# A change to a kernel

A Trainium2 kernel in raw Bass. Each change is traced through the code before it is run; then its result is given, and at the end why.

## The inputs

From the reference program:

~~~python
D_MODEL = 1024
BATCH = 1
SEQ = 512
DEPTH = 1
N_META = 16
BLOCK_Q = 128
RMS_EPS = 1e-6
MLA_HEADS = 16
MLA_Q_RANK = 256
MLA_KV_RANK = 128
MLA_NOPE_DIM = 64
MLA_ROPE_DIM = 32
MLA_V_DIM = 64
MLA_WIDTH = MLA_HEADS * MLA_V_DIM
MLA_SCALE = 1.0 / math.sqrt(MLA_NOPE_DIM + MLA_ROPE_DIM)
ROPE_THETA = 10000.0
FOX_HEADS = 16
FOX_HEAD_DIM = 64
FOX_WIDTH = FOX_HEADS * FOX_HEAD_DIM
FOX_SCALE = 1.0 / math.sqrt(FOX_HEAD_DIM)
IN_SPLITS = (MLA_Q_RANK, MLA_KV_RANK, MLA_ROPE_DIM, MLA_WIDTH,
             FOX_WIDTH, FOX_WIDTH, FOX_WIDTH, FOX_HEADS, FOX_WIDTH,
             D_MODEL, D_MODEL)
IN_WIDTH = sum(IN_SPLITS)
DEPTH_2 = 2
EPS = 1e-6
CONV_WIDTH = 3
A_HEADS = 8
A_HEAD_DIM = 64
A_WIDTH = A_HEADS * A_HEAD_DIM
POOL_WINDOWS = (2, 4, 8, 16)
B_GROUPS = len(POOL_WINDOWS)
B_GROUP_DIM = 128
B_WIDTH = B_GROUPS * B_GROUP_DIM
EVEN_IN = 3 * A_WIDTH + B_WIDTH
EVEN_MIX = A_WIDTH + B_WIDTH
CHUNK = 128
C_HEADS = 8
C_HEAD_DIM = 128
C_WIDTH = C_HEADS * C_HEAD_DIM
def setup_inputs(seed=0):
    out = dict(first_inputs(seed))
    for name, value in second_inputs(seed + 1).items():
        if name != "x":
            out[name + "_2"] = value
    return out
def setup_inputs(seed=0):
    import zlib
    import numpy as np
    out = dict(_drawn_inputs(seed))
    spreads = {}
    factors = {'sgu_norm_2': 4.754, 'b_spatial_2': 3.314, 'b_conv_ffn_2': 6.063}
    for name, (base, spread) in spreads.items():
        noise = np.random.default_rng([zlib.crc32(name.encode()), seed]).standard_normal(out[name].shape)
        drawn = base * np.exp(spread * noise) if base else spread * noise
        out[name] = __import__('jax').numpy.asarray(drawn.astype(out[name].dtype))
    for name, factor in factors.items():
        out[name] = (out[name] * factor).astype(out[name].dtype)
    return out
~~~

## The kernel

This version passes the check below. Parts that the changes do not touch are left out, as marked.

~~~python
from contextlib import ExitStack
import math
import numpy as np
import concourse.bass as bass
from concourse import mybir
F32 = mybir.dt.float32
F32R = mybir.dt.float32r
BF16 = mybir.dt.bfloat16
ACT = mybir.ActivationFunctionType
ALU = mybir.AluOpType
AX = mybir.AxisListType
P = 128
D = 1024
KT = D // P
SEQ = 512
# ... lines 16 to 19 left out
EPS = 1e-6
# ... lines 21 to 26 left out
MLA_SCALE = 1.0 / math.sqrt(NOPE + ROPE)
# ... lines 28 to 39 left out
W_GA = W_ZF + D
W_GB = W_GA + D
# ... lines 42 to 48 stand in the diff
    "pro_act": ("f1", "f2", "f3", "sq1", "kpe", "sq2", "forget", "sd1", "rb1", "hi1", "hi2", "sq3", "sd2",
        "rb2", "hi3"),
# ... lines 51 to 54 left out
SEVEN = ("p1", "p4", "p3", "p2", "p6", "p5", "p7")
OF_LAST = (1, 2)
ORDER = ([(PLAIN, p) for p in (0, 3, 4, 5, 6)] + [(f, p) for f in range(PLAIN + 1, FT) for p in range(7)]
# ... lines 58 to 68 stand in the diff
VEC_ROWS = (("pre_g", 8), ("q_g", 2), ("kv_g", 1), ("post_g", 8), ("mix_g", 16), ("ffn_g", 16),
            ("pool_scale", 4), ("sgu_g", 8), ("conv_a", 12), ("final_g", 8))
# ... lines 71 to 109 left out
def hybrid_blocks_kernel(nc, a, rope_t, consts, out):
    forget_dram = nc.dram_tensor("forget_rows", [HEADS, 2, LEN], F32, kind="Internal").ap()
    with ExitStack() as ctx:
# ... lines 113 to 115 left out
        def sem(name):
            if name not in sems:
                sems[name] = ctx.enter_context(nc.semaphore(name))
            return sems[name]
        ps = ctx.enter_context(nc.psum_tensor("ps", [P, 8 * 512], F32))
        def bank(b, lo=0, hi=512, rows=slice(0, P)):
            return ps[rows, b * 512 + lo:b * 512 + hi]
# ... lines 123 to 125 left out
        wsp = sb("w_split", [P, 2, 2, UNIT], F32R)
# ... lines 127 to 198 left out
        gpad, at = view(tmp, rest, 2, 516)
        cnv, at = view(tmp, at, 2, SEQ)
        hid, at = view(tmp, at, 1, SEQ)
        rbc_ffn, at = view(tmp, at, 1, SEQ)
# ... lines 203 to 228 left out
        def ffn_vec(layer, row, f):
            c = N_VEC + layer * FFN_ROWS + row * FT + f
            return vec[:, c:c + 1] if isinstance(f, int) else vec[:, bass.ds(c, 1)]
        def idx(i):
            return i if isinstance(i, int) else bass.ds(i, 1)
        def loop(eng, n, body):
            body(0, True, n == 1)
            if n > 3:
                with eng.Fori(1, n - 1) as i:
# ... lines 238 to 244 left out
        def w_load(sp, c, parts, i=0, k=0):
            if c >= 2 or k:
                sp.wait_ge(sem("w_lo"), num(c, i, k) - 1)
# ... lines 248 to 270 left out
        def w_hi(act, c, i=0, k=0, kind=None):
            if c >= len(KINDS):
                return
            kind = kind or KINDS[c]
            half = k // 2
            act.wait_ge(sem(f"w_load{c % 2}"), 32 * (c // 2 + 1) + (i * (32 * half) if k else 0))
            if c >= 2:
                act.wait_ge(sem("w_used"), num(c, i, k) - 1)
            pieces = split_pairs(kind, raw[:, c % 2, :], wsp[:, c % 2, HI, :])
            for n, (src, dst) in enumerate(pieces):
                ins = act.copy(dst, src)
            ins.then_inc(sem("w_hi"), 1)
        def w_lo(eng, c, i=0, k=0, kind=None, cuts=1):
            if c >= len(KINDS):
                return
            kind = kind or KINDS[c]
            eng.wait_ge(sem("w_hi"), num(c, i, k) + 1)
            src = split_pairs(kind, raw[:, c % 2, :], wsp[:, c % 2, HI, :])
            dst = split_pairs(kind, raw[:, c % 2, :], wsp[:, c % 2, LO, :])
            n = UNIT // cuts
            for (r, hi), (_, lo) in zip(src, dst):
                if kind == "full" and cuts > 1:
                    for at_ in range(0, UNIT, n):
                        ins = eng.tensor_tensor(lo[:, at_:at_ + n], r[:, at_:at_ + n], hi[:, at_:at_ + n], ALU.subtract)
                else:
                    ins = eng.tensor_tensor(lo, r, hi, ALU.subtract)
            ins.then_inc(sem("w_lo"), 1)
        CUTS = 4
        def w_ready(pe, c, i=0, k=0):
            pe.wait_ge(sem("w_lo"), num(c, i, k) + 1)
# ... lines 301 to 311 left out
        def product_low_last(pe, out_ap, c, moving, ks, start, ready, stop=False):
# ... lines 313 to 321 left out
        def product(pe, out_ap, c, moving, ks=range(KT), start=True, stop=True, n0=0, ready=None):
            last = None
            total = [(k, ws, ms) for k in ks for ws, ms in PASSES]
            for n, (k, ws, ms) in enumerate(total):
                if ready and n % len(PASSES) == 0:
                    ready(k)
                last = pe.matmul(out_ap, w_tile(c, ws, k - n0), moving(k, ms),
                                 start=start and n == 0, stop=stop and n == len(total) - 1,
                                 skip_group_check=True)
            return last
# ... lines 332 to 394 left out
        def act_prologue(act):
# ... lines 396 to 430 left out
            act.activation(fe, fe, ACT.Exp, scale=-1.0).then_inc(sem("pro_act"), 1)
            act.wait_ge(sem("pro_act"), PRO_STEP["pro_act"].index("f2") + 1)
            act.activation(fe, fe, ACT.Ln, bias=1.0).then_inc(sem("pro_act"), 1)
# ... lines 434 to 441 left out
            act.wait_ge(sem("w_used"), PRO + 3)
# ... lines 443 to 447 left out
            act.activation(cqd, bank(6, 0, NQ), ACT.Sqrt, scale=1.0 / (Q_RANK * MLA_SCALE ** 2),
                           bias=EPS / MLA_SCALE ** 2).then_inc(sem("pro_act"), 1)
# ... lines 450 to 454 left out
            act.wait_ge(sem("w_used"), PRO + 4)
# ... lines 456 to 460 left out
            act.activation(sd, bank(7, 0, 5), ACT.Sqrt, scale=1.0 / KV_RANK, bias=EPS).then_inc(sem("pro_act"), 1)
# ... lines 462 to 514 left out
            dve.wait_ge(sem("w_used"), PRO + 1)
# ... lines 516 to 583 left out
        def pe_prologue(pe):
# ... lines 585 to 617 left out
            pe.wait_ge(sem("w_hi"), PRO + 1)
# ... lines 619 to 625 left out
            halves(PRO, (0, 1), (6, 7), 96, (2,)).then_inc(sem("w_used"), 1)
            w_ready(pe, PRO + 1)
            product(pe, bank(2), PRO + 1, u_real).then_inc(sem("w_used"), 1)
            vectors()
            w_ready(pe, PRO + 2)
            product(pe, bank(3), PRO + 2, u_real).then_inc(sem("w_used"), 1)
# ... lines 632 to 640 left out
            halves(PRO + 3, (4, 5), range(3, KT)).then_inc(sem("w_used"), 1)
# ... lines 642 to 765 left out
                ins.then_inc(sem("w_used"), 1)
        def mla_units(s, c):
            return (c + 1, c, c + 2) if isinstance(s, int) and s == 0 else (c, c + 1, c + 2)
        def products_mla(pe, s, c, kk=0, i=0):
# ... lines 770 to 797 left out
                mla_q(pe, 0, qkv, 0).then_inc(sem("w_used" if later else "qn_done"), 1)
# ... lines 799 to 806 left out
            def z(b, c, ks):
                if ks[0] == 0 and later and b == 2:
                    pe.wait_ge(sem("w_hi"), num(c, i, kk) + 1)
# ... lines 810 to 820 left out
                    ins.then_inc(sem("w_used"), 1)
# ... lines 822 to 873 left out
                    ins.then_inc(sem("w_used"), 1)
# ... lines 875 to 888 left out
                    ins.then_inc(sem("w_used"), 1)
# ... lines 890 to 945 left out
        def act_z(act, tile, b, c, kk=0, i=0):
            act.wait_ge(sem("w_used"), num(c, i, kk) + 1)
            z = bank(b) if isinstance(tile, int) else bank(b).rearrange("p (a n) -> p a n", a=1)
            act.activation(big[:, idx(tile), :], z, ACT.Copy, scale=0.5).then_inc(sem("z_read"), 1)
# ... lines 950 to 986 left out
        def old_scores_done(eng, s):
            if not (isinstance(s, int) and s < 2):
                eng.wait_ge(sem("scores"), 8 * s - 8)
# ... lines 990 to 992 left out
                    act.wait_ge(sem("w_used"), num(c, i, kk) + 1)
            else:
                act.wait_ge(sem("w_used"), num(c, i, kk) + 1)
# ... lines 996 to 1012 left out
                    act.wait_ge(sem("w_used"), num(c + 1, i, kk) + 1)
# ... lines 1014 to 1019 left out
            act.wait_ge(sem("w_used"), num(c + 2, i, kk) + 1)
# ... lines 1021 to 1032 left out
                    act.wait_ge(sem("w_used"), num(mla_units(s, c)[0], i, kk) + 1)
# ... lines 1034 to 1211 left out
        def gate(eng, pr):
            eng.wait_ge(sem("z_silu"), pr + 1)
            eng.wait_ge(sem("o_summed"), 2 * pr + 2)
            z = big[:, idx(pr), :]
            o = o_sum[:, 0, :] if isinstance(pr, int) else o_sum
            eng.tensor_tensor(z, o, z, ALU.mult).then_inc(sem("gated"), 1)
# ... lines 1218 to 1227 left out
        def rope_low(eng, s, par, hh):
            eng.wait_ge(sem("rope_hi"), s + 1)
            rows = pe_rows(hh)
            q = q_t[2 * par + hh][rows]
            eng.tensor_tensor(q[:, LO, :], rot[rows, 0, :], q[:, HI, :], ALU.subtract).then_inc(sem("rope_lo"), 1)
# ... lines 1233 to 1321 left out
        def pool_rows(pool, g, par):
            pool.wait_ge(sem("scores"), 8 * (g + PAIRS - 1))
            if isinstance(g, int):
                pool.wait_ge(sem("pm_copied"), 8 * (g + PAIRS - 1))
                pool.wait_ge(sem("w_lo"), C8 + 3 * g + 1)
# ... lines 1327 to 1355 left out
        def pool_step(pool, s, attn, gemm, par, c, kk=0, i=0, nxt=None):
            pr = s - 1
            if isinstance(s, int) and s == 0:
                w_lo(pool, c + 2)
                pool.wait_ge(sem("w_lo"), c + 3)
# ... lines 1361 to 1444 left out
        def pe_mix(pe):
            def body(n, first, last):
                for j in range(2 if first else 0, 4):
# ... lines 1448 to 1451 left out
                    if j < 2:
                        moving = u_real
                    else:
                        moving = lambda k, part, j=j: o_r[:, 8 * (j - 2) + k, part, :]
                    ready = (lambda k: pe.wait_ge(sem("o_lo"), 8 * (j - 2) + k + 1)) if first else None
                    product(pe, bank(j), c, moving, ready=ready).then_inc(sem("w_used"), 1)
# ... lines 1458 to 1467 left out
                    act.wait_ge(sem("w_used"), MIX + j + 1 + 4 * n)
# ... lines 1469 to 1477 left out
                act.wait_ge(sem("w_used"), MIX + 3 + 4 * n)
                w_hi(act, MIX + 4, n, 4, "full")
                act.wait_ge(sem("w_used"), MIX + 4 + 4 * n)
# ... lines 1481 to 1490 left out
        def dve_mix(dve):
# ... lines 1492 to 1496 left out
            dve.wait_ge(sem("w_lo"), MIX + 4)
# ... lines 1498 to 1505 left out
                    dve.wait_ge(sem("w_used"), MIX + j + 3 + 4 * n)
# ... lines 1507 to 1545 left out
            units(1, range(0, 8), 0).then_inc(sem("w_used"), 1)
            pe_final_early(pe)
            units(0, range(8, 16), 1)
            units(0, range(16, FT), 2).then_inc(sem("w_used"), 1)
# ... lines 1550 to 1554 left out
            units(1, range(19, FT), 2).then_inc(sem("w_used"), 1)
            pe_final_half(pe, 1)
        def pe_residual(pe, name, moving, ready, tag, banks_read, order=range(KT)):
# ... lines 1558 to 1560 left out
            def woven():
# ... lines 1562 to 1567 left out
                        ins.then_inc(sem("w_used"), 1)
                    elif k >= KT - 4:
                        product(pe, bank(1), c0 + 1, moving, (k - KT + 4,), start=k == KT - 4, stop=False)
                product(pe, bank(1), c0 + 1, moving, range(3, KT), start=False).then_inc(sem("w_used"), 1)
            def body(i, first, last):
# ... lines 1573 to 1575 left out
                for j in range(2):
# ... lines 1577 to 1584 left out
                            .then_inc(sem("w_used"), 1)
                    else:
                        k0 = 0
                        for m, ks in enumerate(DOWN):
                            c = c0 + 3 * j + m
                            w_ready(pe, c, i, 6)
                            product(pe, bank(j), c, moving, range(k0, k0 + ks), start=m == 0, stop=m == 2, n0=k0,
                                    ready=ready if first and j == 0 else None) \
                                .then_inc(sem("w_used"), 1)
                            k0 += ks
            loop(pe, KT // 2, body)
        def load_residual(sp, name, dram, after_first=None):
# ... lines 1597 to 1616 left out
        def act_residual(act, name, gain, tag):
            c0, per = FIRST[name], res_units(name)
            def body(i, first, last):
                for j in range(2):
                    if tag == "down1" and last and j == 1:
                        act.wait_ge(sem("w_used"), LAST + 1)
# ... lines 1623 to 1627 left out
                        act.wait_ge(sem("w_used"), num(c, i, 2 * per) + 1)
# ... lines 1629 to 1636 left out
                    if gain:
                        hn = h[:, idx(n), :]
                        dst = next_u(tag, n, HI)
                        act.activation(dst, hn, ACT.Copy, scale=vcol(*gain_at(gain, n))).then_inc(sem("hs_hi"), 1)
# ... lines 1641 to 1659 left out
                    dve.wait_ge(sem("w_used"), num(c0 + per * j + per - 1, i, 2 * per) + 1)
# ... lines 1661 to 1709 left out
        def act_stats(act, tag, bc=True, tok=False):
            act.wait_ge(sem("summed"), norms_done(tag))
            if tok:
                act.activation(sstok, bank(6, 0, NQ), ACT.Sqrt, scale=1.0 / D, bias=EPS).then_inc(sem("rms_tok"), 1)
            if bc:
                act.activation(norm_row(tag), bank(7), ACT.Sqrt, scale=1.0 / D, bias=EPS).then_inc(sem("rms"), 1)
# ... lines 1716 to 1733 left out
        def pe_out(pe):
            for n in range(KT):
# ... lines 1736 to 1738 left out
                if n < KT - 1:
                    product(pe, bank(n % 4), OUT + n, u_real,
                            ready=(lambda k: pe.wait_ge(sem("mr_lo"), k + 1)) if n == 0 else None) \
                        .then_inc(sem("w_used"), 1)
                else:
                    product(pe, bank(n % 4), OUT + n, u_real, range(KT - 1), stop=False)
                    pe_token_sums(pe, "out", 6, False)
                    product(pe, bank(n % 4), OUT + n, u_real, (KT - 1,), start=False).then_inc(sem("w_used"), 1)
# ... lines 1747 to 1765 left out
        def act_out(act):
            act.activation(rtok[:, 0:1], ones[:, 0:1], ACT.Sqrt)
            for n in range(KT):
                act.wait_ge(sem("w_used"), OUT + n + 1)
# ... lines 1770 to 1779 left out
            act.activation(sstok, bank(6, 0, NQ), ACT.Sqrt, scale=1.0 / D, bias=EPS).then_inc(sem("rms"), 1)
# ... lines 1781 to 1789 left out
        def dve_out(dve):
# ... lines 1791 to 1801 left out
            def scale(n):
# ... lines 1803 to 1835 left out
        def pe_even(pe):
# ... lines 1837 to 1845 left out
            def low(k):
                h_ready(pe, "e")(k)
# ... lines 1848 to 1851 left out
                        ins.then_inc(sem("w_used"), 1)
# ... lines 1853 to 1865 left out
            pe.wait_ge(sem("w_hi"), EZ + 3)
# ... lines 1867 to 1877 left out
            ins.then_inc(sem("w_used"), 1)
            w_ready(pe, EZ + 3)
            product(pe, bank(3), EZ + 3, u_real).then_inc(sem("w_used"), 1)
            for g in range(GROUPS):
                for j in range(3):
# ... lines 1883 to 1888 left out
                    product(pe, bank(4 + j), conv_unit(g) + j, u_real).then_inc(sem("w_used"), 1)
# ... lines 1890 to 1897 left out
        def act_even(act):
            units = iter(range(EZ + 2, EZ + 4 * GROUPS + 3))
            def hi():
                w_hi(act, next(units))
# ... lines 1902 to 1904 left out
            def first_tap(g):
                act.wait_ge(sem("e_read"), 3 * g + 2)
                act.activation(ecv[:, 0, :], cpad[:, 0, 0:SEQ], ACT.Copy, scale=vcol("conv_a", g)) \
# ... lines 1908 to 1913 left out
            act.activation(sstok, bank(6, 0, NQ), ACT.Sqrt, scale=1.0 / D, bias=EPS).then_inc(sem("rms"), 1)
# ... lines 1915 to 1933 left out
            for q in range(GROUPS):
# ... lines 1935 to 1937 left out
                    act.wait_ge(sem("w_used"), POOL + 1)
                act.activation(mix_r[:, GROUPS + q, HI, :], bank(q), ACT.Copy, scale=vcol("pool_scale", q)) \
# ... lines 1940 to 1949 left out
        def dve_even(dve):
# ... lines 1951 to 1961 left out
            def lo():
                w_lo(dve, next(units))
            def pool_sums(g):
                dve.wait_ge(sem("w_used"), EZ + g + 1)
# ... lines 1966 to 1987 left out
                dve.wait_ge(sem("w_used"), conv_unit(g) + 1)
# ... lines 1989 to 1993 left out
                dve.wait_ge(sem("w_used"), conv_unit(g) + 2)
                dve.tensor_tensor(cv, bank(5), cv, ALU.mult).then_inc(sem("e_read"), 1)
            def conv_taps(g):
                dve.wait_ge(sem("e_t0"), g + 1)
                for tap in (1, 2):
                    link(dve.scalar_tensor_tensor(out=ecv[:, 0, :], in0=cpad[:, 0, tap:tap + SEQ],
                                                  scalar=vcol("conv_a", 4 * tap + g), in1=ecv[:, 0, :],
                                                  op0=ALU.mult, op1=ALU.add))
            def conv_third(g):
                dve.wait_ge(sem("w_used"), conv_unit(g) + 3)
# ... lines 2004 to 2059 left out
        XS = {kind: (xs_u, xs_b, xs_t)[n // 4 + n // 6][:, (n, n, n, n, n - 4, n - 4, 0)[n]] for n, kind in enumerate(X_ORDER)}
        X_STEPS = KT + len(X_ORDER)
        R_BANK, T_BANK, Q_BANK, CONV_BANK = 4, 6, 7, 2
        def pair_of(fs, pos):
# ... lines 2064 to 2070 stand in the diff
            q = QUARTERS.index(name)
            if gs % 2 == PLAIN % 2:
# ... lines 2073 to 2079 stand in the diff
        def summed_to(layer, i, gs, which):
            return num(2 * (N_PAIR * layer + gs - PLAIN) + SUMMED.index(which) + 1, i, 8)
# ... lines 2082 to 2087 left out
        def per_tile(layer, i, fs, back=0):
            return num(FT * layer + fs + 1 - back, i, 4)
        def used(layer, i, fs, pos):
            return num(N_PROD * layer + NTH[fs, pos] + 1, i, 28)
        def loaded(eng, layer, i, gs):
            eng.wait_ge(sem(f"pair_load{gs % 2}"), num(64 * (N_PAIR // 2 * layer + (gs - PLAIN) // 2 + 1), i, 128))
        def low_split(eng, layer, i, fs, pos):
            mine = [a_ for a_ in ORDER if (a_[1] in POOL_LO) == (pos in POOL_LO)]
            per = sum((p in POOL_LO) == (pos in POOL_LO) for p in range(7))
            eng.wait_ge(sem("s_lo_pool" if pos in POOL_LO else "s_lo"),
                        num(len(mine) * layer + mine.index((fs, pos)) + 1, i, 4 * per))
# ... lines 2099 to 2108 stand in the diff
            t = FIRST["ffn", layer]
            gate, up = a["w_ffn_gate_2"][layer], a["w_ffn_up_2"][layer]
            col = gs * P if isinstance(i, int) else sp.snap(i * (4 * P) + gs * P)
            for name in ("u1", "g1", "u2", "g2"):
# ... lines 2113 to 2119 left out
                elif gs % 2 != PLAIN % 2 and name in ("u1", "u2"):
                    sp.wait_ge(sem("w_lo"), t + 2 * PLAIN - (1 if name == "u1" else 0))
# ... lines 2122 to 2126 left out
        def load_ffn(sp, layer):
            c0 = FIRST[("ffn", layer)]
            for f in range(PLAIN):
                for j in range(2):
# ... lines 2131 to 2140 stand in the diff
            sp.wait_ge(sem("fourth_sum"), added_to(layer, 0, FT - 1))
            low_split(sp, layer, 0, FT - 1, 4)
# ... lines 2143 to 2147 left out
        def pe_seventh(pe, layer, i, fs, pos):
            kind, gs = SEVEN[pos], pair_of(fs, pos)
            low_split(pe, layer, i, fs, pos)
            if isinstance(i, int) and gs == PLAIN:
                pe.wait_ge(sem("x_dve"), X_STEPS * layer + KT + X_ORDER.index(kind) + 1)
            if kind == "p1":
                out_ = bank(R_BANK + gs % 2, 0, HT)
                if not (isinstance(i, int) and gs < PLAIN + 2):
                    pe.wait_ge(sem("ffn_a_done"), per_tile(layer, i, gs, 2))
            elif kind == "p2":
                out_ = bank(T_BANK, 0, HT)
                if not (isinstance(i, int) and gs == PLAIN):
                    pe.wait_ge(sem("combined"), combined(layer, i, gs - 1, "gate_left"))
            elif kind == "p5":
                out_ = bank(Q_BANK, 0, HT)
                if not (isinstance(i, int) and gs == PLAIN):
                    pe.wait_ge(sem("combined"), combined(layer, i, gs - 1, "gate_right"))
            elif kind in ("p4", "p3"):
                out_ = bank(R_BANK + gs % 2, 0, HT) if kind == "p4" else bank(Q_BANK, 0, HT)
                pe.wait_ge(sem("combined"), combined(layer, i, gs, "up_right"))
            else:
                out_ = bank(R_BANK + gs % 2, 0, HT)
                pe.wait_ge(sem("snap"), snapped(layer, i, gs, {"p6": 1, "p7": 2}[kind]))
            for kk in range(4):
                for n, (ws, ms) in enumerate(PASSES):
                    ins = pe.matmul(out_, split_slot(layer, fs, pos, ws)[:, kk * P:(kk + 1) * P], XS[kind][:, kk, ms, :],
                                    start=kind in ("p1", "p2", "p5") and kk == 0 and n == 0, stop=kk == 3 and n == 2,
                                    skip_group_check=True)
            ins.then_inc(sem("s_used"), 1)
        def pe_ffn(pe, layer, tag):
            c0 = FIRST[("ffn", layer)]
            def moving(k, part):
                return u_ffn[:, k, part, :]
            for j in range(2 * PLAIN):
                if j == 2:
                    pe.wait_ge(sem("w_hi"), c0 + 3)
                    product_low_last(pe, bank(2), c0 + 2, moving, range(KT), True, lambda: w_ready(pe, c0 + 2), True) \
                        .then_inc(sem("w_used"), 1)
                    continue
# ... lines 2187 to 2193 stand in the diff
            def period(i, fs):
                for pos in range(7):
                    if (fs, pos) in NTH:
                        pe_seventh(pe, layer, i, fs, pos)
            periods(pe, period)
        def act_seventh(act, layer, i, fs, pos):
            kind, gs = SEVEN[pos], pair_of(fs, pos)
            if kind in ("p1", "p2", "p4"):
                loaded(act, layer, i, gs)
            else:
                if kind in ("p5", "p6"):
                    act.wait_ge(sem("summed_w"), summed_to(layer, i, gs, 1 if kind == "p5" else 2))
                else:
                    act.wait_ge(sem("third_sum" if kind == "p7" else "fourth_sum"), added_to(layer, i, gs))
            n = NTH[fs, pos]
# ... lines 2209 to 2215 stand in the diff
            eng.wait_ge(sem("s_hi"), used(layer, i, fs, pos))
            src = quarter(layer, pair_of(fs, pos), WEIGHT_OF[SEVEN[pos]])
            eng.tensor_tensor(split_slot(layer, fs, pos, LO), src, split_slot(layer, fs, pos, HI), ALU.subtract) \
                .then_inc(sem("s_lo_pool" if pos in POOL_LO else "s_lo"), 1)
# ... lines 2220 to 2222 left out
        X_SOURCE = {"p1": B11, "p2": B21, "p3": B22, "p4": T4, "p5": T1N, "p6": T2, "p7": T3}
        X_SUMMED = {"p5": 1, "p6": 2, "p7": 3, "p4": 4}
        def act_x(act, layer, kind):
            if kind in X_SUMMED:
                act.wait_ge(sem("x_sum"), 4 * layer + X_SUMMED[kind])
            else:
                act.wait_ge(sem("x_dve"), X_STEPS * layer + KT)
            dst = XS[kind][:, :, HI, :]
            ins = act.activation(dst, X_SOURCE[kind], ACT.Copy, scale=-1.0) if kind == "p6" else act.copy(dst, X_SOURCE[kind])
            ins.then_inc(sem("x_hi"), 1)
        def dve_x(dve, layer, kind):
            dve.wait_ge(sem("x_hi"), len(X_ORDER) * layer + X_ORDER.index(kind) + 1)
            hi, lo = XS[kind][:, :, HI, :], XS[kind][:, :, LO, :]
            if kind == "p6":
                ins = dve.scalar_tensor_tensor(out=lo, in0=X_SOURCE[kind], scalar=-1.0, in1=hi, op0=ALU.mult, op1=ALU.subtract)
            else:
                ins = dve.tensor_tensor(lo, X_SOURCE[kind], hi, ALU.subtract)
            ins.then_inc(sem("x_dve"), 1)
        def dve_x_token(dve, layer, ks):
            for k in ks:
                dve.scalar_tensor_tensor(out=x_tok[:, k, :], in0=h[:, k, :], scalar=vcol("ffn_g", KT * layer + k),
                                         in1=rbc_ffn[:, 0, :], op0=ALU.mult, op1=ALU.mult).then_inc(sem("x_dve"), 1)
# ... lines 2245 to 2252 left out
            b = bank(CONV_BANK + fs % 2)
            return b if isinstance(i, int) else b.rearrange("p (a n) -> p a n", a=1)
# ... lines 2255 to 2285 stand in the diff
                    act.wait_ge(sem("ffn_conv"), num(2 * FT * layer + 2 * gs - 2, i, 8))
                act.wait_ge(sem("s_used"), used(layer, i, gs, {1: 0, 2: 4, 3: 6}[which]))
                dst = {1: gpad[:, gs % 2, 2:2 + HT], 2: gpad[:, gs % 2, 2 + HT:2 + SEQ], 3: up2[:, gs % 2, :]}[which]
                act.copy(dst, bank(R_BANK + gs % 2, 0, HT)).then_inc(sem("snap"), 1)
            def first_tap(i, gs):
                act.wait_ge(sem("combined"), combined(layer, i, gs, "gate_left"))
                act.wait_ge(sem("combined"), combined(layer, i, gs, "gate_right"))
                act.wait_ge(sem("ffn_a_lo"), per_tile(layer, i, gs, 2))
                act.activation(bank(CONV_BANK + gs % 2), gpad[:, gs % 2, 0:SEQ], ACT.Copy,
                               scale=ffn_vec(layer, 0, at_tile(act, i, gs))).then_inc(sem("ffn_tap"), 1)
            def pair_silu(i, gs):
                act.wait_ge(sem("ffn_conv"), num(2 * FT * layer + 2 * gs + 2, i, 8))
                act.activation(cnv[:, gs % 2, :], bank(CONV_BANK + gs % 2), ACT.Silu,
                               bias=ffn_vec(layer, 3, at_tile(act, i, gs))).then_inc(sem("ffn_silu"), 1)
            def hidden_hi(i, gs):
                act.wait_ge(sem("ffn_a_done"), per_tile(layer, i, gs))
                act.copy(a_r[:, idx(at_tile(act, i, gs)), HI, :], conv_bank(gs, i)).then_inc(sem("ffn_a_hi"), 1)
            def hi_ahead(i, fs, pos):
                nxt = later(fs, pos, 3)
                if nxt:
                    act_seventh(act, layer, i, *nxt)
            def period(i, fs):
                begun, carried = fs < FT, fs > PLAIN
# ... lines 2309 to 2321 stand in the diff
                    hi_ahead(i, fs, 2)
                if begun:
                    hi_ahead(i, fs, 3)
                    if not carried:
                        act_x(act, layer, "p3")
                if carried:
                    first_tap(i, fs - 1)
                if fs == FT:
                    act.wait_ge(sem("s_used"), N_PROD * (layer + 1))
                    w_hi(act, c0 + 2 * PLAIN + 1)
# ... lines 2332 to 2334 left out
                if carried:
                    pair_silu(i, fs - 1)
# ... lines 2337 to 2342 stand in the diff
        def at_tile(eng, i, gs):
            return gs if isinstance(i, int) else 4 * i + gs
        def pool_ffn(pool, layer, tag):
# ... lines 2346 to 2352 stand in the diff
                    low_split(pool, layer, i, gs - 2, 5)
                    pool.wait_ge(sem("summed_w"), summed_to(layer, i, gs - 2, 2))
                pool.tensor_tensor(quarter(layer, gs, "e"), quarter(layer, gs, "u1"), quarter(layer, gs, "u2"), ALU.add) \
                    .then_inc(sem("summed_w"), 1)
            def third_sum(i, gs):
                pool.wait_ge(sem("summed_w"), summed_to(layer, i, gs, 1))
                pool.dma_start(quarter(layer, gs, "u1"), quarter(layer, gs, "g1"), accum_op=ALU.add) \
                    .then_inc(sem("third_sum"), 16)
            def second_sum(i, gs):
                low_split(pool, layer, i, gs, 0)
                pool.wait_ge(sem("third_sum"), added_to(layer, i, gs))
                dst = quarter(layer, gs, "g1")
                pool.tensor_tensor(dst, dst, quarter(layer, gs, "e"), ALU.add).then_inc(sem("summed_w"), 1)
            def fourth_sum(i, gs):
                low_split(pool, layer, i, gs, 4)
# ... lines 2368 to 2382 stand in the diff
                    third_sum(i, fs + 1)
                fourth_sum(i, fs)
                for pos in POOL_LO:
                    seventh_low(pool, layer, i, fs, pos)
                if fs < FT - 1:
                    second_sum(i, fs + 1)
            for fs in range(PLAIN, FT):
                period(0, fs)
        def dve_ffn(dve, layer, tag):
            c0 = FIRST[("ffn", layer)]
            dve_stats(dve, tag)
# ... lines 2394 to 2400 stand in the diff
                for tap in (1, 2):
                    dve.scalar_tensor_tensor(out=c, in0=gpad[:, gs % 2, tap:tap + SEQ],
                                             scalar=ffn_vec(layer, tap, at_tile(dve, i, gs)), in1=c,
                                             op0=ALU.mult, op1=ALU.add).then_inc(sem("ffn_conv"), 1)
                    if tap == 1:
                        dve.wait_ge(sem("ffn_conv"), num(2 * FT * layer + 2 * gs + 1, i, 8))
            def plain_hidden(f):
                dve.wait_ge(sem("ffn_scaled"), PLAIN * layer + f + 1)
# ... lines 2409 to 2415 stand in the diff
            plain_gate(0)
            w_lo(dve, c0 + 2)
            dve_x_token(dve, layer, range(0, 4))
            taps(0, 0, cnv[:, 0, :])
# ... lines 2420 to 2435 stand in the diff
                dve.tensor_tensor(bank(R_BANK + gs % 2, HT, SEQ), bank(Q_BANK, 0, HT), up2[:, gs % 2, :], ALU.add) \
                    .then_inc(sem("combined"), 1)
            def add_gate_left(i, gs):
                dve.wait_ge(sem("snap"), snapped(layer, i, gs, 1))
                dve.wait_ge(sem("s_used"), used(layer, i, gs, 3))
                left = gpad[:, gs % 2, 2:2 + HT]
                dve.tensor_tensor(left, bank(T_BANK, 0, HT), left, ALU.add).then_inc(sem("combined"), 1)
            def add_gate_right(i, gs):
                dve.wait_ge(sem("snap"), snapped(layer, i, gs, 2))
                dve.wait_ge(sem("s_used"), used(layer, i, gs + 1, 2))
                right = gpad[:, gs % 2, 2 + HT:2 + SEQ]
                dve.tensor_tensor(right, bank(Q_BANK, 0, HT), right, ALU.add).then_inc(sem("combined"), 1)
            def hidden(i, gs):
                dve.wait_ge(sem("ffn_silu"), per_tile(layer, i, gs))
                dve.wait_ge(sem("s_used"), used(layer, i, gs + 1, 1))
                dve.wait_ge(sem("combined"), combined(layer, i, gs, "up_right"))
                dve.scalar_tensor_tensor(out=bank(CONV_BANK + gs % 2), in0=bank(R_BANK + gs % 2), scalar=-1.0,
                                         in1=cnv[:, gs % 2, :], op0=ALU.mult, op1=ALU.mult).then_inc(sem("ffn_a_done"), 1)
# ... lines 2454 to 2457 left out
            def lo_ahead(i, fs, pos):
                nxt = later(fs, pos, 3)
                if nxt and nxt[1] not in POOL_LO:
                    seventh_low(dve, layer, i, *nxt)
            def period(i, fs):
                begun, carried = fs < FT, fs > PLAIN
# ... lines 2464 to 2476 stand in the diff
                    hidden_low(i, fs - 2)
# ... lines 2478 to 2481 left out
                if begun:
                    lo_ahead(i, fs, 3)
                    if not carried:
                        dve_x(dve, layer, "p3")
                if carried:
                    taps(i, fs - 1, bank(CONV_BANK + (fs - 1) % 2))
                if fs == FT:
                    w_lo(dve, c0 + 2 * PLAIN + 1)
# ... lines 2490 to 2493 left out
                if carried:
# ... lines 2495 to 2500 stand in the diff
        OV, OU = FIRST["odd_v"], FIRST["odd_u"]
# ... lines 2502 to 2517 left out
        def pe_odd(pe):
# ... lines 2519 to 2537 left out
                ins.then_inc(sem("w_used"), 1)
# ... lines 2539 to 2545 left out
            def u_product(n):
                w_ready(pe, OU + n)
                pe.wait_ge(sem("ov_read"), n + 1) if n < 4 else pe.wait_ge(sem("ou_read"), n - 3)
                product(pe, bank(n % 4), OU + n, u_real).then_inc(sem("w_used"), 1)
# ... lines 2550 to 2566 left out
        def act_odd(act):
            act_stats(act, "down0", bc=True, tok=True)
            for m in range(2 * KT):
                act.wait_ge(sem("w_used"), OV + m + 1)
                w_hi(act, OV + m + 2)
                for n in V_CHUNKS.get(m, ()):
# ... lines 2573 to 2578 left out
                    act.activation(v, bank(4 * half + t), ACT.Gelu, scale=rtok[:, t:t + 1]).then_inc(sem("ov_read"), 1)
# ... lines 2580 to 2584 left out
                if m == 10:
                    act.wait_ge(sem("ssv"), 1)
                    act.activation(ssv, ssv, ACT.Sqrt, scale=1.0 / D, bias=EPS).then_inc(sem("sdv"), 1)
                if 11 <= m < 15:
# ... lines 2589 to 2592 left out
                    act.activation(ws_r[t][:, HI, :], wst[:, 0, :], ACT.Copy, scale=rsv[:, t:t + 1]) \
# ... lines 2594 to 2603 left out
        def dve_odd(dve):
            w_lo(dve, OV + 2)
# ... lines 2606 to 2613 left out
            for m in range(1, 2 * KT):
                w_lo(dve, OV + m + 2)
# ... lines 2616 to 2634 left out
                    dve.wait_ge(sem("w_used"), OU + n + 1)
# ... lines 2636 to 2663 left out
        def h_ready(pe, tag):
            return lambda k: pe.wait_ge(sem("hs"), hs_before(tag) + k + 1)
        FIN_BANK = {(t, half): (2 + t if half == 0 else (6, 7, 2, 3)[t]) for t in range(NQ) for half in range(2)}
        OWN = ((0, 1), (2, 3))
        def store(eng, t, half):
            cols = slice(half * SEQ, (half + 1) * SEQ)
            eng.dma_start(out[t * P:(t + 1) * P, cols], y_out[t][:, cols]).then_inc(sem("stored"), 16)
# ... lines 2671 to 2708 left out
        def act_final(act):
            act.wait_ge(sem("acc_done"), acc_before("down1") + KT - 2)
            for half in range(2):
# ... lines 2712 to 2715 left out
                act.activation(sstok[:, 2 * half:2 * half + 2], token_bank(2 * half, 2 * half + 2), ACT.Sqrt,
                               scale=1.0 / D, bias=EPS).then_inc(sem("rms_tok"), 1)
                act.wait_ge(sem("rtok"), 2 + half)
                act.wait_ge(sem("fin_t"), 1)
                for t in OWN[half]:
                    act.activation(y_out[t][:, 0:SEQ], bank(FIN_BANK[t, 0]), ACT.Copy, scale=rtok[:, t:t + 1]) \
# ... lines 2722 to 2727 left out
                dve.wait_ge(sem("w_used"), LAST + 2 + half)
# ... lines 2729 to 2856 left out
~~~

## The check

Each version is built for the chip and then run in the instruction-level simulator with its race detector on. The run must end, and the outputs must be finite and agree with the reference within bounds. A version can fail by a data race, a semaphore race, a deadlock, NaN or inf, wrong values, a read of memory that it has not written, or a refusal by the build. The simulator fills memory that was never written with NaN and refuses most reads of bytes that still belong to an earlier tile.

## Change 1, to the kernel above

~~~diff
--- before.py
+++ after.py
@@ -42,7 +42,7 @@
 GROUPS = 4
 DFF = 2816
 FT = DFF // P
-PLAIN = 2
+PLAIN = 4
 HT = SEQ // 2
 QUARTER = 4 * P
 PRO_STEP = {
@@ -58,11 +58,12 @@
          + [(FT, p) for p in OF_LAST])
 NTH = {at: n for n, at in enumerate(ORDER)}
 N_PROD = len(ORDER)
+LAST_TWO = ORDER[-2:]
 N_PAIR = FT - PLAIN
 POOL_LO = (5, 6)
 WEIGHT_OF = {"p1": "g1", "p2": "g2", "p3": "g2", "p4": "u2", "p5": "e", "p6": "g1", "p7": "u1"}
 QUARTERS = ("g1", "u1", "u2", "g2")
-X_ORDER = ("p1", "p2", "p6", "p5", "p7", "p4", "p3")
+X_ORDER = ("p1", "p2", "p5", "p6", "p7", "p4", "p3")
 DOWN = (8, 8, 6)
 C_HEADS = 8
 UNIT = KT * P
@@ -2064,7 +2065,7 @@
             return fs - 1 if pos in OF_LAST else fs
         def later(fs, pos, ahead):
             n = NTH[fs, pos] + ahead
-            return ORDER[n] if n < N_PROD else None
+            return ORDER[n] if n < N_PROD - 2 else None
         def quarter(layer, gs, name):
             if name == "e":
                 return esum[:, gs % 2, :]
@@ -2073,7 +2074,7 @@
                 return raw_b[:, q, :]
             return raw[:, (FIRST["ffn", layer] + q // 2) % 2, q % 2 * QUARTER:(q % 2 + 1) * QUARTER]
         def split_slot(layer, fs, pos, part):
-            n = NTH[fs, pos]
+            n = NTH[fs, pos] - 2 * ((fs, pos) in LAST_TWO)
             return wsp[:, (FIRST["ffn", layer] + n // 2) % 2, part, n % 2 * QUARTER:(n % 2 + 1) * QUARTER]
         SUMMED = (1, 2)
         COMBINED = ("gate_left", "up_right", "gate_right")
@@ -2099,10 +2100,10 @@
         def periods(eng, period):
             period(0, PLAIN)
             period(0, PLAIN + 1)
-            with eng.Fori(0, 4) as i:
+            with eng.Fori(0, 3) as i:
                 for j in range(4):
                     period(i, PLAIN + 2 + j)
-            for fs in range(PLAIN + 18, FT + 1):
+            for fs in range(PLAIN + 14, FT + 1):
                 period(0, fs)
         def load_pair(sp, layer, i, gs):
             first = gs < PLAIN + 2 and isinstance(i, int)
@@ -2131,10 +2132,10 @@
                     w_load(sp, c0 + 2 * f + j, panel(a["w_ffn_up_2" if j else "w_ffn_gate_2"][layer], f * P))
             load_pair(sp, layer, 0, PLAIN)
             load_pair(sp, layer, 0, PLAIN + 1)
-            with sp.Fori(0, 4) as i:
+            with sp.Fori(0, 3) as i:
                 for j in range(4):
                     load_pair(sp, layer, i, PLAIN + 2 + j)
-            for gs in range(PLAIN + 18, FT):
+            for gs in range(PLAIN + 14, FT):
                 load_pair(sp, layer, 0, gs)
         def down_first(sp, layer, dram):
             c0 = FIRST[("down", layer)]
@@ -2187,7 +2188,12 @@
                 w_ready(pe, c0 + j)
                 if j < 2:
                     pe.wait_ge(sem("h_tile"), hs_before(tag) + KT - 1 + j)
-                product(pe, bank(j), c0 + j, moving, ready=h_ready(pe, tag) if j == 0 else None) \
+                if j >= 4:
+                    if j % 2:
+                        pe.wait_ge(sem("ffn_a_done"), FT * layer + j // 2 - 1)
+                    else:
+                        pe.wait_ge(sem("ffn_g_read"), PLAIN * layer + j // 2 - 1)
+                product(pe, bank(j % 4), c0 + j, moving, ready=h_ready(pe, tag) if j == 0 else None) \
                     .then_inc(sem("w_used"), 1)
                 if j == 0:
                     pe_stats(pe, tag)
@@ -2209,7 +2215,7 @@
             if isinstance(i, int) and n < 4:
                 act.wait_ge(sem("w_used"), FIRST["ffn", layer] + 2 * PLAIN - 1 + n // 2)
             else:
-                before = ORDER[n - 4]
+                before = ORDER[n - (2 if (fs, pos) in LAST_TWO else 4)]
                 act.wait_ge(sem("s_used"), used(layer, i, *before))
             act.copy(split_slot(layer, fs, pos, HI), quarter(layer, gs, WEIGHT_OF[kind])).then_inc(sem("s_hi"), 1)
         def seventh_low(eng, layer, i, fs, pos):
@@ -2255,31 +2261,46 @@
         def act_ffn(act, layer, tag):
             c0 = FIRST[("ffn", layer)]
             act_stats(act, tag)
-            act.wait_ge(sem("w_used"), c0 + 1)
-            w_hi(act, c0 + 2)
             def tap(f):
                 act.wait_ge(sem("ffn_g_read"), PLAIN * layer + f + 1)
-                act.activation(cnv[:, f, :], gpad[:, f, 0:SEQ], ACT.Copy, scale=ffn_vec(layer, 0, f)) \
+                if f > 1:
+                    act.wait_ge(sem("ffn_a_done"), FT * layer + f - 1)
+                act.activation(cnv[:, f % 2, :], gpad[:, f % 2, 0:SEQ], ACT.Copy, scale=ffn_vec(layer, 0, f)) \
                     .then_inc(sem("ffn_tap"), 1)
             def silu(f):
                 act.wait_ge(sem("ffn_conv"), 2 * FT * layer + 2 * f + 2)
-                act.activation(cnv[:, f, :], cnv[:, f, :], ACT.Silu, bias=ffn_vec(layer, 3, f)).then_inc(sem("ffn_silu"), 1)
+                act.activation(cnv[:, f % 2, :], cnv[:, f % 2, :], ACT.Silu, bias=ffn_vec(layer, 3, f)).then_inc(sem("ffn_silu"), 1)
             def plain_hi(f):
                 act.wait_ge(sem("ffn_a_done"), FT * layer + f + 1)
                 act.copy(a_r[:, f, HI, :], hid[:, 0, :]).then_inc(sem("ffn_a_hi"), 1)
+            def plain_unit(j):
+                act.wait_ge(sem("w_used"), c0 + j - 1)
+                w_hi(act, c0 + j)
+            plain_unit(2)
             tap(0)
             silu(0)
-            w_hi(act, c0 + 3)
+            plain_unit(3)
             plain_hi(0)
+            plain_unit(4)
             act_x(act, layer, "p1")
+            tap(1)
+            silu(1)
             act_x(act, layer, "p2")
-            tap(1)
+            plain_unit(5)
+            act_x(act, layer, "p5")
+            plain_hi(1)
+            plain_unit(6)
+            tap(2)
+            silu(2)
+            act_x(act, layer, "p6")
+            plain_unit(7)
+            act_x(act, layer, "p7")
+            plain_hi(2)
+            act_x(act, layer, "p4")
             act_seventh(act, layer, 0, *ORDER[0])
-            act_x(act, layer, "p6")
+            tap(3)
             act_seventh(act, layer, 0, *ORDER[1])
-            act_x(act, layer, "p5")
-            silu(1)
-            act_x(act, layer, "p7")
+            silu(3)
             act_seventh(act, layer, 0, *ORDER[2])
             def snap(i, gs, which):
                 if which < 3:
@@ -2309,13 +2330,12 @@
                 if carried:
                     snap(i, fs - 1, 3)
                 if fs == FT:
-                    act.wait_ge(sem("s_used"), N_PROD * (layer + 1) - 2)
+                    act_seventh(act, layer, 0, *LAST_TWO[1])
                     w_hi(act, c0 + 2 * PLAIN)
                 if begun:
                     hi_ahead(i, fs, 0)
                     if not carried:
-                        plain_hi(1)
-                        act_x(act, layer, "p4")
+                        plain_hi(PLAIN - 1)
                     snap(i, fs, 1)
                 if carried and begun:
                     hi_ahead(i, fs, 1)
@@ -2337,6 +2357,8 @@
                 if begun:
                     hi_ahead(i, fs, 5)
                     hi_ahead(i, fs, 6)
+                if fs == FT - 1:
+                    act_seventh(act, layer, 0, *LAST_TWO[0])
                 if carried:
                     hidden_hi(i, fs - 1)
             periods(act, period)
@@ -2346,7 +2368,7 @@
             pool.wait_ge(sem("rbc"), norms_done(tag))
             def scaled(f):
                 pool.wait_ge(sem("ffn_silu"), FT * layer + f + 1)
-                pool.tensor_tensor(cnv[:, f, :], cnv[:, f, :], rbc_ffn[:, 0, :], ALU.mult).then_inc(sem("ffn_scaled"), 1)
+                pool.tensor_tensor(cnv[:, f % 2, :], cnv[:, f % 2, :], rbc_ffn[:, 0, :], ALU.mult).then_inc(sem("ffn_scaled"), 1)
             def first_sum(i, gs):
                 loaded(pool, layer, i, gs)
                 if not (isinstance(i, int) and gs < PLAIN + 2):
@@ -2368,15 +2390,17 @@
                 pool.wait_ge(sem("summed_w"), summed_to(layer, i, gs, 2))
                 pool.dma_start(quarter(layer, gs, "g2"), quarter(layer, gs, "g1"), accum_op=ALU.add) \
                     .then_inc(sem("fourth_sum"), 16)
-            first_sum(0, PLAIN)
-            third_sum(0, PLAIN)
             scaled(0)
             pool_x(pool, layer, 0)
             pool_x(pool, layer, 1)
-            second_sum(0, PLAIN)
             scaled(1)
             pool_x(pool, layer, 2)
             pool_x(pool, layer, 3)
+            scaled(2)
+            first_sum(0, PLAIN)
+            third_sum(0, PLAIN)
+            second_sum(0, PLAIN)
+            scaled(3)
             def period(i, fs):
                 if fs < FT - 1:
                     first_sum(i, fs + 1)
@@ -2394,7 +2418,7 @@
             dve.memset(gpad[:, :, 0:2], 0.0)
             def plain_gate(f):
                 dve.wait_ge(sem("w_used"), c0 + 2 * f + 1)
-                dve.tensor_tensor(gpad[:, f, 2:2 + SEQ], bank(2 * f), rbc_ffn[:, 0, :], ALU.mult) \
+                dve.tensor_tensor(gpad[:, f % 2, 2:2 + SEQ], bank(2 * (f % 2)), rbc_ffn[:, 0, :], ALU.mult) \
                     .then_inc(sem("ffn_g_read"), 1)
             def taps(i, gs, c):
                 dve.wait_ge(sem("ffn_tap"), per_tile(layer, i, gs))
@@ -2409,7 +2433,7 @@
                 dve.wait_ge(sem("w_used"), c0 + 2 * f + 2)
                 if f:
                     dve.wait_ge(sem("ffn_a_lo"), FT * layer + f)
-                dve.tensor_tensor(hid[:, 0, :], bank(2 * f + 1), cnv[:, f, :], ALU.mult).then_inc(sem("ffn_a_done"), 1)
+                dve.tensor_tensor(hid[:, 0, :], bank(2 * (f % 2) + 1), cnv[:, f % 2, :], ALU.mult).then_inc(sem("ffn_a_done"), 1)
             def plain_low(f):
                 dve.wait_ge(sem("ffn_a_hi"), FT * layer + f + 1)
                 dve.tensor_tensor(a_r[:, f, LO, :], hid[:, 0, :], a_r[:, f, HI, :], ALU.subtract).then_inc(sem("ffn_a_lo"), 1)
@@ -2420,16 +2444,29 @@
             dve_x_token(dve, layer, range(4, KT))
             w_lo(dve, c0 + 3)
             plain_hidden(0)
+            plain_low(0)
+            plain_gate(1)
+            w_lo(dve, c0 + 4)
             dve_x(dve, layer, "p1")
-            plain_low(0)
+            taps(0, 1, cnv[:, 1, :])
             dve_x(dve, layer, "p2")
-            plain_gate(1)
-            taps(0, 1, cnv[:, 1, :])
+            w_lo(dve, c0 + 5)
+            plain_hidden(1)
+            plain_low(1)
+            dve_x(dve, layer, "p5")
+            plain_gate(2)
+            w_lo(dve, c0 + 6)
+            taps(0, 2, cnv[:, 0, :])
+            dve_x(dve, layer, "p6")
+            w_lo(dve, c0 + 7)
+            plain_hidden(2)
+            plain_low(2)
+            dve_x(dve, layer, "p7")
+            dve_x(dve, layer, "p4")
+            plain_gate(3)
             seventh_low(dve, layer, 0, *ORDER[0])
-            dve_x(dve, layer, "p6")
+            taps(0, 3, cnv[:, 1, :])
             seventh_low(dve, layer, 0, *ORDER[1])
-            dve_x(dve, layer, "p5")
-            dve_x(dve, layer, "p7")
             seventh_low(dve, layer, 0, *ORDER[2])
             def add_up_right(i, gs):
                 dve.wait_ge(sem("snap"), snapped(layer, i, gs, 3))
@@ -2464,13 +2501,13 @@
                 if carried:
                     add_up_right(i, fs - 1)
                 if fs == FT:
+                    seventh_low(dve, layer, 0, *LAST_TWO[1])
                     w_lo(dve, c0 + 2 * PLAIN)
                 if begun:
                     lo_ahead(i, fs, 0)
                     if not carried:
-                        plain_hidden(1)
-                        plain_low(1)
-                        dve_x(dve, layer, "p4")
+                        plain_hidden(PLAIN - 1)
+                        plain_low(PLAIN - 1)
                 if carried and begun:
                     lo_ahead(i, fs, 1)
                 if carried and fs > PLAIN + 1:
@@ -2495,6 +2532,8 @@
                     hidden(i, fs - 1)
                 if begun:
                     lo_ahead(i, fs, 6)
+                if fs == FT - 1:
+                    seventh_low(dve, layer, 0, *LAST_TWO[0])
                 if fs == FT:
                     hidden_low(i, FT - 1)
             periods(dve, period)
~~~

### Trace

1. The hunks in order.
 - `PLAIN` goes from 2 to 4. This shifts `ORDER`, `N_PAIR` and every semaphore base formed from them.
 - `LAST_TWO = ORDER[-2:]` is new. `X_ORDER` swaps p5 and p6.
 - `later` stops two products early. `split_slot` moves the last two back by 2.
 - `periods` and `load_ffn` loop 3 times, with a tail from `PLAIN + 14`.
 - `pe_ffn` reuses banks 0 to 3 for j = 4..7, behind `ffn_a_done` and `ffn_g_read`.
 - `act_seventh` waits on `ORDER[n - 2]` for the last two.
 - The ACT, Pool and DVE prologues are rewritten for four plain tiles. `cnv` and `gpad` are indexed by `f % 2`.
 - The last two splits are issued explicitly at `FT - 1` and `FT`.

2. Counts. FT = 22 and N_PAIR = 18. ORDER has 5 + 17*7 + 2 = 126 entries, n = 0..125. Periods are 4 and 5, then 3*4 covering 6..17, then 18..22. Loads cover 4..21. Each loop trip adds 28 products and 64*2 per pair-load parity, which matches `used(..., 28)` and `num(..., i, 128)`. The middle trip i = 1 gives tiles 10..13. Per layer, 9 pairs of each parity match `N_PAIR // 2`.

3. Plain PSUM banks. j = 4 writes bank 0 and waits `ffn_g_read >= PLAIN*layer + 1`, so gate 0 has been read. j = 5 writes bank 1 after `ffn_a_done >= FT*layer + 1`, so hidden 0 has been read. j = 6 waits for g_read 2 (bank 2), and j = 7 for a_done 2 (bank 3). DVE reads `bank(2 * (f % 2))` and its neighbour, which are the same banks. No collision is seen here.

4. Is `cnv` or `gpad` overwritten early? Tap 2 writes `cnv[:,0]` after a_done 1, when `plain_hidden(0)` has read it. Tap 3 waits for a_done 2. `plain_gate(2)` writes `gpad[:,0]` on DVE. By then DVE has waited for ffn_tap 1 (the ACT read), and its own taps finished before silu 0, which `plain_hidden(0)` follows through `ffn_scaled`. `plain_gate(3)` likewise follows tap 1, silu 1 and hidden 1. `hid` is rewritten only after `ffn_a_lo >= f`, and low f waited for `ffn_a_hi`.

5. Weight units. `plain_unit(j)` waits `w_used >= c0 + j - 1`, so unit j-2 is consumed before its `wsp` slot is rewritten. The raw buffer for unit c waits for the split of c-2. Pair 5 loads over raw after `w_lo` reaches t+7 for u1 and t+8 for u2. Those are the splits of units 6 and 7, which sit in the matching halves. The first-load wait for `raw_b` is not printed.

6. Can the prologue deadlock? Walk of DVE:
 - Gate 0, low 2, taps 0 (ACT tap 0), low 3 (ACT unit 3 after silu 0), hidden 0 (Pool scaled 0), low 0 (ACT hi 0).
 - Gate 1 (product 2), w_lo 4 (ACT unit 4), p1, taps 1, p2 (ACT after silu 1), w_lo 5 (product 3).
 - Hidden 1 (scaled 1), low 1. ACT issues p5 before hi 1 and needs x_sum 1, which Pool supplies ahead of scaled 1.
 - Gate 2 (product 4), w_lo 6, taps 2, p6, w_lo 7 (product 5 needs a_done 1), hidden 2 (scaled 2, after pool_x 3), low 2. ACT issues p7 before hi 2 and needs only x_sum 3.
 - p7, p4, gate 3 (product 6 needs g_read 2), low split of ORDER[0], taps 3.

 The printed waits contain no cycle. The body of `pool_x` is left out.

7. Pool's `second_sum(0, 4)` waits for the low split of ORDER[0]. DVE reaches that without `scaled(3)`, because hidden 3 is in the first period. ACT's ORDER[2] (p6) waits for summed_w 2, which is this sum. ACT's ORDER[0] came earlier, so the chain closes. `scaled(3)` follows, and `plain_hidden(PLAIN - 1)` gets its count.

8. The X order. ACT issues p1, p2, p5, p6, p7, p4 and then p3 in the period. DVE does the same, and both equal the new `X_ORDER`. The `x_hi` and `x_dve` counts are positional. PE's p6 wait (index 3) now covers p5 too, harmlessly. p5 and p6 swap places inside `xs_u`.

9. Hand-over to pairs.
 - `act_seventh` for n = 0, 1 waits `w_used >= c0+7`, freeing the slot of unit 6. For n = 2, 3 it waits c0+8.
 - `first_tap(4)` writes bank 2, last read by gate 3. ACT saw that through `ffn_g_read` in tap 3.
 - `first_tap(5)` writes bank 3 after `ffn_a_lo >= FT*layer + 4`, past hidden 3.
 - `snap(4, 1)` writes `gpad[:,0]`. silu 3 waited for ffn_conv 8, so taps 2 are done.
 - `pair_silu` on `cnv` 0 and 1 follows hi 2 and hi 3.

10. The tail. n = 124 has n//2 = 62, the parity of unit c0+8, which the down unit needs. The shift to 122, 123 moves both to the other slot.
 - LAST_TWO[0] is (22,1). ACT issues it at the end of period 21 and waits for use of n = 122, (21,5). PE can reach (21,5): its low split is Pool's, and its ACT split was issued by `hi_ahead(21, 2)`. `combined` gate_right of 20 comes from DVE earlier in the period. The hidden_hi(20) behind it is not a prerequisite.
 - LAST_TWO[1] waits for n = 123, s_used 124, after snap(21,3). That wait also covers n = 120, 121, so `w_hi(c0 + 2*PLAIN)` may take its slot even though the old wait is gone.
 - The second down unit waits `N_PROD*(layer+1)`, past both uses.

11. Split counters. `hi_ahead` now stops at 123, then 124 and 125 follow, so s_hi stays in order. DVE's last `s_lo` entries are n = 121, 124, 125, as `mine.index` counts. DVE writes LO for 124 after s_hi, which followed PE's use of 122. The overwrite is ordered through ACT.

12. Does an overlay bite? `a_r` tiles 2 and 3 are now written while products 6 and 7 may still read `u_ffn`, and p4 is copied into `xs_b` before the last plain product. The placement of `u_ffn`, `x_tok`, `xs_u` and `xs_b` is left out, so no fault follows from the printed lines. The old code already wrote `a_r` tile 0 and p1, p2 while later plain products could run.

13. Weighing. Slots, banks, counts and the dependency walk all close. The riskiest visible access is the reuse of the 122, 123 slots by the last two splits, closed by `before = ORDER[n - (2 if (fs, pos) in LAST_TWO else 4)]`. What remains is the unseen overlay of `a_r` tiles 2 and 3 or `xs_b` with live operands, which would surface as a race. The forecast is a pass.

Verdict before the run: it passes the check (chance of passing: 75 in 100).

### Result

The version passed the check. It also gave the right result on a Trainium2 chip.

## Why change 1 passed

A near version failed with a data race:

~~~text
RaceCondition: Single-core race (core 0)
READ(w_split) without proper synchronization with prior op WRITE(w_split) which is Activation instruction #1093, but this READ is only synchronized with Activation instructions through #1092.
Prior Instruction I-5109 : ACT TensorCopy wait:S[w_used]>=124 out=[dt.float32r@w_split_set+2048:[[4096, 128], [1, 1024]]] in=[dt.float32@w_raw_set+1024:[[2048, 128], [1, 1024]]]  update:S[w_hi]++1
[cut]
~~~

From that version to this one:

~~~diff
--- before.py
+++ after.py
@@ -59,4 +59,5 @@
 NTH = {at: n for n, at in enumerate(ORDER)}
 N_PROD = len(ORDER)
+LAST_TWO = ORDER[-2:]
 N_PAIR = FT - PLAIN
 POOL_LO = (5, 6)
@@ -2065,5 +2066,5 @@
         def later(fs, pos, ahead):
             n = NTH[fs, pos] + ahead
-            return ORDER[n] if n < N_PROD else None
+            return ORDER[n] if n < N_PROD - 2 else None
         def quarter(layer, gs, name):
             if name == "e":
@@ -2074,5 +2075,5 @@
             return raw[:, (FIRST["ffn", layer] + q // 2) % 2, q % 2 * QUARTER:(q % 2 + 1) * QUARTER]
         def split_slot(layer, fs, pos, part):
-            n = NTH[fs, pos]
+            n = NTH[fs, pos] - 2 * ((fs, pos) in LAST_TWO)
             return wsp[:, (FIRST["ffn", layer] + n // 2) % 2, part, n % 2 * QUARTER:(n % 2 + 1) * QUARTER]
         SUMMED = (1, 2)
@@ -2215,5 +2216,5 @@
                 act.wait_ge(sem("w_used"), FIRST["ffn", layer] + 2 * PLAIN - 1 + n // 2)
             else:
-                before = ORDER[n - 4]
+                before = ORDER[n - (2 if (fs, pos) in LAST_TWO else 4)]
                 act.wait_ge(sem("s_used"), used(layer, i, *before))
             act.copy(split_slot(layer, fs, pos, HI), quarter(layer, gs, WEIGHT_OF[kind])).then_inc(sem("s_hi"), 1)
@@ -2330,5 +2331,5 @@
                     snap(i, fs - 1, 3)
                 if fs == FT:
-                    act.wait_ge(sem("s_used"), N_PROD * (layer + 1) - 2)
+                    act_seventh(act, layer, 0, *LAST_TWO[1])
                     w_hi(act, c0 + 2 * PLAIN)
                 if begun:
@@ -2357,4 +2358,6 @@
                     hi_ahead(i, fs, 5)
                     hi_ahead(i, fs, 6)
+                if fs == FT - 1:
+                    act_seventh(act, layer, 0, *LAST_TWO[0])
                 if carried:
                     hidden_hi(i, fs - 1)
@@ -2499,4 +2502,5 @@
                     add_up_right(i, fs - 1)
                 if fs == FT:
+                    seventh_low(dve, layer, 0, *LAST_TWO[1])
                     w_lo(dve, c0 + 2 * PLAIN)
                 if begun:
@@ -2529,4 +2533,6 @@
                 if begun:
                     lo_ahead(i, fs, 6)
+                if fs == FT - 1:
+                    seventh_low(dve, layer, 0, *LAST_TWO[0])
                 if fs == FT:
                     hidden_low(i, FT - 1)
~~~

The riskiest place is the tail. With `PLAIN = 4`, `N_PROD` is 126, so the last two products are n = 124 and 125 and n // 2 = 62. That is even, so `split_slot` without the shift puts them in the `wsp` half of unit `c0 + 2 * PLAIN` = c0 + 8.

The near version's ACT waited only for `N_PROD * (layer + 1) - 2`, which covers products up to n = 123. It then ran `w_hi` over the HI parts that the last two matmuls still had to read. The message names an ACT TensorCopy of 1024 elements into `w_split_set+2048` that increments `w_hi`, and a READ not ordered with it. The reader is not named; it is likely the `pe_seventh` matmuls.

With `PLAIN = 2` the same wait was safe: `N_PROD` was 140, and n = 138 and 139 gave 69, the other half from c0 + 4.

Here `n = NTH[fs, pos] - 2 * ((fs, pos) in LAST_TWO)` moves both products to the half of 122 and 123. `before = ORDER[n - (2 if ...` orders that reuse. `act_seventh(act, layer, 0, *LAST_TWO[1])` waits for 124 uses in layer 0, so 120 and 121 are also finished before `w_hi`. Unit c0 + 9 waits for all 126. The rule comes from the message: a read must be synchronized with the earlier write.

The trace in hindsight. The forecast was right. Step 10 decided it: it found the shared parity, the move to the other half and the wait that replaces the removed one.

Step 12 is false in "`a_r` tiles 2 and 3 are now written while products 6 and 7 may still read `u_ffn`". Tile 2 can be. Tile 3 cannot: `plain_hidden(3)` waits `w_used` >= c0 + 8, so all eight products are done before its `ffn_a_done`. Step 13 repeats "`a_r` tiles 2 and 3"; only tile 2 was open.

Steps 5, 6 and 12 rested partly on left-out lines: the first `raw_b` wait, the body of `pool_x` and the placement of the overlays. The pass reports no fault there in the simulator; the chip run gave the right result but does not prove the ordering.

To carry over. When a change alters the number of products that rotate through shared weight slots, recompute the slot parity of the last products against the next units that take those slots, and check that each overwriting copy waits for the last reader of the part it overwrites.
